# A change to a kernel

A Trainium2 kernel in Tile for eight cores. Each change is traced through the code before it is run; then its result is given, and at the end why.

## The inputs

From the reference program:

~~~python
D_MODEL = 1024
BATCH = 1
SEQ = 1024
DEPTH = 1
CHUNK = 64
CONV_WIDTH = 512
CONV_GROUPS = 8
CONV_TAPS = 3
N_HEADS = 8
HEAD_DIM = 64
ATTN_WIDTH = N_HEADS * HEAD_DIM
D_FF = 4 * D_MODEL
Q_BLOCK = 128
N_MOD = 6
EPS = 1e-6
IN_COLS = 3 * CONV_WIDTH + 3 * ATTN_WIDTH + 2 * D_MODEL
kernel_name = "hybrid_shortconv_stickbreaking_block"
_drawn_inputs = setup_float32
def setup_float32(seed: int = 0) -> dict:
    key = jax.random.key(0)
    ks = jax.random.split(key, 16)
    f32 = jnp.float32
    L, D = DEPTH, D_MODEL
    def nrm(k, shape, fan_in):
        return jax.random.normal(k, shape, f32) * (fan_in ** -0.5)
    def gain(k):
        return 1.0 + 0.05 * jax.random.normal(k, (L, D), f32)
    return {
        "x": jax.random.normal(ks[0], (BATCH, SEQ, D), f32),
        "c": jax.random.normal(ks[1], (BATCH, D), f32),
        "w_ada": nrm(ks[2], (L, D, N_MOD * D), D) * 0.5,
        "b_ada": 0.01 * jax.random.normal(ks[3], (L, N_MOD * D), f32),
        "g_pre_mix": gain(ks[4]),
        "g_post_mix": gain(ks[5]),
        "g_pre_mlp": gain(ks[6]),
        "g_post_mlp": gain(ks[7]),
        "w_in": nrm(ks[8], (L, D, IN_COLS), D),
        "conv_w": nrm(ks[9], (L, CONV_TAPS, CONV_WIDTH), CONV_TAPS),
        "w_proj_conv": nrm(ks[10], (L, CONV_WIDTH, D), CONV_WIDTH),
        "w_proj_attn": nrm(ks[11], (L, ATTN_WIDTH, D), ATTN_WIDTH),
        "w_out": nrm(ks[12], (L, D, D), D),
        "w_mlp_in": nrm(ks[13], (L, D, D_FF), D),
        "w_mlp_out": nrm(ks[14], (L, D_FF, D), D_FF),
    }
def setup_float32(seed=0):
    import zlib
    import numpy as np
    out = dict(_drawn_inputs(seed))
    spreads = {}
    factors = {'b_ada': 3.55, 'g_post_mlp': 2.777}
    for name, (base, spread) in spreads.items():
        noise = np.random.default_rng([zlib.crc32(name.encode()), seed]).standard_normal(out[name].shape)
        drawn = base * np.exp(spread * noise) if base else spread * noise
        out[name] = __import__('jax').numpy.asarray(drawn.astype(out[name].dtype))
    for name, factor in factors.items():
        out[name] = (out[name] * factor).astype(out[name].dtype)
    return out
def setup_inputs():
    return {k: jnp.asarray(v).astype(jnp.bfloat16) for k, v in setup_float32(0).items()}
~~~

## The kernel

This version passes the check below. Parts that the changes do not touch are left out, as marked.

~~~python
from contextlib import ExitStack
import numpy as np
from concourse import mybir, bass
import concourse.tile as tile
from concourse.libnrt import PhysicalAddress, get_dma_mask_from_physical, logical_to_physical_core_id
ACT = mybir.ActivationFunctionType
ALU = mybir.AluOpType
AX = mybir.AxisListType
BF = mybir.dt.bfloat16
F32 = mybir.dt.float32
ET = mybir.EngineType
G8 = [list(range(8))]
SH = ("core_a", "core_b", "hbm")
EPS = 1e-6
NEG = 30000.0
# ... lines 16 to 18 left out
        "w_ada": (None, SH, None),
        "c": (None, SH),
        "conv_w": (None, None, SH),
    }
def _consts():
    j = np.arange(128)[:, None]
    m = np.arange(128)[None, :]
    ident = (j == m).astype(np.float32)
    ntri = -(j >= m).astype(np.float32)
    nones = -np.ones((128, 128), np.float32)
    mask = np.where(j >= m, -NEG, 0.0).astype(np.float32)
    return np.concatenate([ident, ntri, nones, mask], axis=1).astype(mybir.dt.np(BF))
def _parity():
    r = np.arange(8)[:, None] % 2
    return np.repeat(r, 128, axis=1).astype(np.float32).astype(mybir.dt.np(BF))
def kernel(tc, ins, outs):
    nc = tc.nc
    x_in = ins["x"][0]
    out = outs[0][0]
    pid = nc.partition_id()
    es = ExitStack()
    with es:
        sb = es.enter_context(tc.sbuf_pool(name="sb", bufs=1))
        ps = es.enter_context(tc.psum_pool(name="ps", bufs=1))
        es1 = ExitStack()
        s1 = es1.enter_context(tc.sbuf_pool(name="s1", bufs=1))
        es.enter_context(tc.manual_schedule(engines={ET.PE, ET.Activation, ET.DVE, ET.Pool, ET.SP}))
        def mm_tile(name):
            return ps.tile([128, 512], F32, name=name, tag="mm", bufs=2)
        def zz_tile(name):
            return ps.tile([128, 512], F32, name=name, tag="zz", bufs=4)
        def tp_tile(name):
            return ps.tile([128, 8, 128], BF, name=name, tag="tp", bufs=1)
        def acc_tile(name):
            return ps.tile([128, 512], F32, name=name, tag="acc", bufs=1)
        def small(name, n=1, dt=F32):
            return sb.tile([128, n], dt, name=name)
        xr = sb.tile([128, 1024], BF, name="xr")
        nc.sync.dma_start(out=xr[:], in_=x_in)
        cT = small("cT", 1, BF)
        nc.scalar.dma_start(out=cT[:], in_=ins["c"][:, :].rearrange("b p -> p b"))
        wada = s1.tile([128, 6144], BF, name="wada")
        wa_in = ins["w_ada"][0]
        nc.scalar.dma_start(out=wada[:, 0:2048], in_=wa_in[:, 0:2048])
        cst = sb.tile([128, 512], BF, name="cst")
        ctab = nc.inline_tensor(_consts(), name="consts_tab")
        ptab = nc.inline_tensor(_parity(), name="parity_tab")
        nc.sync.dma_start(out=cst[:], in_=ctab[:])
        ident = cst[:, 0:128]
        ntri = cst[:, 128:256]
        nones = cst[:, 256:384]
        maskb = cst[:, 384:512]
        prm = s1.tile([128, 128], BF, name="prm")
        nc.vector.memset(prm[:], 0.0)
        prm2 = s1.tile([128, 128], BF, name="prm2")
        nc.vector.memset(prm2[:], 0.0)
        w_in = ins["w_in"][0]
        wraw = s1.tile([128, 8, 640], BF, name="wraw")
        gates = []
        def wcol(s):
            d = nc.sync.dma_start(out=wraw[:, :, 64 * s:64 * s + 64], in_=w_in[:, bass.ds(pid * 64 + 512 * s, 64)].rearrange("(k p) n -> p k n", p=128))
            while gates:
                after(d, gates.pop(), "gate")
        wcol(3)
        nc.sync.dma_start(out=prm[0:48, :], in_=ins["b_ada"][0].rearrange("(j p) -> j p", p=128))
        nc.sync.dma_start(out=prm[48:56, :], in_=ins["g_pre_mix"][0].rearrange("(j p) -> j p", p=128))
        wcol(4)
        wcol(2)
        wcol(5)
        chain = []
        def hold():
            gates.append(nc.gpsimd.nop())
        def after(d, inst, why):
            tc.add_manual_dep(d.ins, inst.ins.name, mybir.DependencyInfo(mybir.DependencyClass.Sync, mybir.DependencyReason.DATA), reason=why)
        def bulk(dst, src):
            d = nc.sync.dma_start(out=dst, in_=src)
            while gates:
                after(d, gates.pop(), "gate")
            if len(chain) >= 2:
                after(d, chain[-2], "throttle")
# ... lines 99 to 108 stand in the diff
        hTb = s1.tile([128, 8, 4, 128], BF, name="hTb")
        tG = sb.tile([128, 8, 2, 128], BF, name="tG")
# ... lines 111 to 126 stand in the diff
        xp = tp_tile("xp")
        xT = s1.tile([128, 8, 128], BF, name="xT")
        for k in range(8):
            nc.tensor.transpose(xp[:, k, :], xh[:, k * 128:(k + 1) * 128], ident)
        nc.vector.tensor_copy(xT[:, 0:4, :], xp[:, 0:4, :])
        nc.scalar.copy(xT[:, 4:8, :], xp[:, 4:8, :])
        msA = small("msA", 16)
        nc.vector.tensor_copy(msA[:], mpA[:, 0:16])
        prmT_ps = mm_tile("prmT_ps")
        nc.tensor.matmul(prmT_ps[:, 0:128], lhsT=prm[:], rhs=ident, start=True, stop=True)
        prmT = small("prmT", 128)
        nc.vector.tensor_copy(prmT[:], prmT_ps[:, 0:128])
        cs = ExitStack()
        cc = cs.enter_context(tc.collective(replica_groups=G8, shared_outs=[mgA[:], hTa[:], hTb[:], mgB[:], tG[:], Ec[:], Ea[:]], sems=7))
        sA, sXa, sXb, sB, sC, sAt, sG = cc.sems
        iA = cc.remote_dma_broadcast_einops(mgA[:], msA[:], remote_sem=sA, repeat="R p f -> S p R f")
        iXa = cc.remote_dma_broadcast_einops(hTa[:].rearrange("p r k t -> p r (k t)"), xT[:, 0:4, :].rearrange("p k t -> p (k t)"), remote_sem=sXa, repeat="R p f -> S p R f")
        iXb = cc.remote_dma_broadcast_einops(hTb[:].rearrange("p r k t -> p r (k t)"), xT[:, 4:8, :].rearrange("p k t -> p (k t)"), remote_sem=sXb, repeat="R p f -> S p R f")
        hold()
        cc.wait_inc(sA, iA, acquire=[mgA[:]])
        keep_warm(12)
        def mod_sum(mg, lo, n, nm):
            md = small("md" + nm, n)
            nc.vector.tensor_reduce(md[:], mg[:].rearrange("p r j -> p j r"), axis=AX.X, op=ALU.add)
            nc.vector.tensor_tensor(md[:], md[:], prmT[:, lo:lo + n], ALU.add)
            return md
        md1 = mod_sum(mgA, 0, 16, "a")
        gs1 = small("gs1", 8)
        nc.vector.scalar_tensor_tensor(gs1[:], md1[:, 8:16], 1.0, prmT[:, 48:56], ALU.add, ALU.mult)
        sh1 = small("sh1", 8, BF)
        nc.vector.tensor_copy(sh1[:], md1[:, 0:8])
# ... lines 158 to 166 stand in the diff
            wscale(k, 128, 384, act=(k % 4 == 2))
        dsp = small("dsp")
        nc.scalar.activation(dsp[:], mhalf[:], ACT.Softplus)
        wcol(0)
        wcol(1)
        nc.sync.dma_start(out=wraw[:, :, 384:640], in_=w_in[:, bass.ds(pid * 256 + 3072, 256)].rearrange("(k p) n -> p k n", p=128))
        nc.sync.dma_start(out=prm2[0:8, :], in_=ins["g_pre_mlp"][0].rearrange("(j p) -> j p", p=128))
        nc.sync.dma_start(out=prm2[8:16, :], in_=ins["g_post_mix"][0].rearrange("(j p) -> j p", p=128))
        nc.sync.dma_start(out=prm2[16:24, :], in_=ins["g_post_mlp"][0].rearrange("(j p) -> j p", p=128))
        for i in range(2):
            nc.sync.dma_start(out=prm2[32:35, 64 * i:64 * i + 64], in_=ins["conv_w"][0])
        nc.sync.dma_start(out=prm2[36:37, :], in_=ptab[bass.ds(pid, 1), :])
        bulk(wada[:, 2048:4096], wa_in[:, 2048:4096])
        bulk(wada[:, 4096:6144], wa_in[:, 4096:6144])
        wpc = sb.tile([128, 4, 1024], BF, name="wpc")
        wpa = sb.tile([128, 4, 1024], BF, name="wpa")
        wo = sb.tile([128, 8, 1024], BF, name="wo")
        for dst, nm in ((wpc, "w_proj_conv"), (wpa, "w_proj_attn")):
            for h in range(2):
                bulk(dst[:, 2 * h:2 * h + 2, :], ins[nm][0][256 * h:256 * (h + 1), :].rearrange("(s p) n -> p s n", p=128))
        for h in range(4):
            bulk(wo[:, 2 * h:2 * h + 2, :], ins["w_out"][0][256 * h:256 * (h + 1), :].rearrange("(k p) n -> p k n", p=128))
        w1 = ins["w_mlp_in"][0]
        w2 = ins["w_mlp_out"][0]
        NG = 8
        wis, wos = [], []
        def load_group(g, pool, bufs):
            a = pool.tile([128, 8, 512], BF, name="wi", tag="w8", bufs=bufs)
            b = pool.tile([128, 4, 1024], BF, name="wmo", tag="w8", bufs=bufs)
            for h in range(2):
                bulk(a[:, 4 * h:4 * h + 4, :], w1[512 * h:512 * (h + 1), g * 512:(g + 1) * 512].rearrange("(k p) n -> p k n", p=128))
            for h in range(2):
                bulk(b[:, 2 * h:2 * h + 2, :], w2[g * 512 + 256 * h:g * 512 + 256 * (h + 1), :].rearrange("(k p) n -> p k n", p=128))
            wis.append(a)
# ... lines 201 to 211 stand in the diff
            nc.vector.tensor_copy(bias[:, gs[0]:gs[-1] + 1], pb[:, gs[0]:gs[-1] + 1])
        def hx(k, c):
            t = hTa if k < 4 else hTb
            return t[:, 4 * c:4 * c + 4, k % 4, :]
        def proj(p, g, c, ks):
            for k in ks:
                nc.tensor.matmul(p[:], lhsT=wt[:, k, g * 128:(g + 1) * 128], rhs=hx(k, c), start=(k == 0), stop=(k == 7))
        qT = s1.tile([64, 1024], BF, name="qT")
        kT = s1.tile([64, 1024], BF, name="kT")
        vT = s1.tile([128, 1024], BF, name="vT")
        vN = s1.tile([128, 8, 128], BF, name="vN")
        bS = s1.tile([128, 512], BF, name="bS")
        uS = s1.tile([128, 1024], BF, name="uS")
        vc = s1.tile([128, 514], BF, name="vc")
        nc.vector.memset(vc[0:64, 0:2], 0.0)
        H = [slice(0, 512), slice(512, 1024)]
# ... lines 228 to 238 stand in the diff
            nc.vector.tensor_scalar(vT[64:128, H[c]], p2[c][64:128, :], bias[64:128, 2:3], None, ALU.add)
        for c in range(2):
            proj(p1[c], 1, c, range(4, 8))
            nc.scalar.activation(qT[:, H[c]], p1[c][64:128, :], ACT.Identity, bias=bq[64:128, :], scale=0.125)
            proj(p2[c], 2, c, range(4, 8))
            nc.vector.tensor_scalar(kT[:, H[c]], p2[c][0:64, :], bias[0:64, 2:3], None, ALU.add)
# ... lines 245 to 275 stand in the diff
                nc.tensor.matmul(mpB[:, j:j + 1], lhsT=wada[:, (16 + j) * 128:(17 + j) * 128], rhs=cT[:], start=True, stop=True)
            nc.vector.tensor_copy(msB[:], mpB[:, 0:32])
            incs["B"] = cc.remote_dma_broadcast_einops(mgB[:], msB[:], remote_sem=sB, repeat="R p f -> S p R f")
            cc.wait_inc(sB, incs["B"], acquire=[mgB[:]])
        p0 = [None, None]
# ... lines 281 to 295 stand in the diff
            yb = s1.tile([128, 512], BF, name="yb")
            nc.vector.tensor_scalar(ya[:], vc[:, 2:514], prmT2[:, 34:35], None, ALU.mult)
            nc.vector.scalar_tensor_tensor(yb[:], vc[:, 1:513], prmT2[:, 33:34], ya[:], ALU.mult, ALU.add)
            nc.vector.scalar_tensor_tensor(ya[:], vc[:, 0:512], prmT2[:, 32:33], yb[:], ALU.mult, ALU.add)
            nc.vector.tensor_tensor(yb[:], ya[:], bS[:], ALU.mult)
            for c in range(2):
                P = slice(64 * c, 64 * c + 64)
                nc.vector.tensor_scalar(oC[0:64, H[c]], yb[P, :], m_even[P, :], None, ALU.mult)
# ... lines 304 to 313 stand in the diff
                if n == 0:
                    pgs[c, i] = mm_tile("pg")
                proj(pgs[c, i], 3 + i, c, range(2 * n, 2 * n + 2))
                if n == 3:
                    tanhs.append((c, i))
                    if phase["exp"]:
                        flush_tanh()
            return run
        def flush_tanh():
            while tanhs:
                c, i = tanhs.pop(0)
                nc.scalar.activation(tg[:, 4 * c:4 * c + 4, i, :], pgs[c, i][:].rearrange("p (s t) -> p s t", s=4), ACT.Tanh, bias=bg[:, i:i + 1], scale=0.5)
# ... lines 326 to 342 stand in the diff
            for h in range(2):
                p = mm_tile("pv")
# ... lines 345 to 352 stand in the diff
                if fillers:
# ... lines 354 to 361 stand in the diff
            p = zz_tile("pz")
            lo = qlo(i, c)
            diag = i >= 4 * c
            nc.tensor.matmul(p[:, lo:512], lhsT=kT[:, i * 128:(i + 1) * 128], rhs=qT[:, c * 512 + lo:(c + 1) * 512], start=True, stop=not diag)
            if diag:
                nc.tensor.matmul(p[:, lo:lo + 128], lhsT=ident, rhs=maskb, start=False, stop=True)
            s = s1.tile([128, 512], BF, name="sp", tag="sp", bufs=8)
            nc.scalar.activation(s[:, lo:512], p[:, lo:512], ACT.Softplus)
            zs[i, c], sp[i, c] = p, s
            last = 4 * c + 3
            if i == last - 1:
                Ss[i, c] = sp[last, c]
            elif i < last - 1:
                S = s1.tile([128, 512], BF, name="S", tag="S", bufs=6)
                l1, l2 = qlo(i + 1, c), qlo(i + 2, c)
                if l2 > l1:
                    nc.vector.tensor_copy(S[:, l1:l2], sp[i + 1, c][:, l1:l2])
                nc.vector.tensor_tensor(S[:, l2:512], Ss[i + 1, c][:, l2:512], sp[i + 1, c][:, l2:512], ALU.add)
                Ss[i, c] = S
        def tri(i, c):
            p = zs[i, c]
            lo = qlo(i, c)
            last = 4 * c + 3
            nc.tensor.matmul(p[:, lo:512], lhsT=ntri, rhs=sp[i, c][:, lo:512], start=False, stop=(i == last), skip_group_check=True)
            if i < last:
                l1 = qlo(i + 1, c)
                nc.tensor.matmul(p[:, l1:512], lhsT=nones, rhs=Ss[i, c][:, l1:512], start=False, stop=True, skip_group_check=True)
            a = s1.tile([128, 512], BF, name="aT", tag="aT", bufs=4)
            nc.scalar.activation(a[:, lo:512], p[:, lo:512], ACT.Exp)
            ats[i, c] = a
        def av(i, c):
            lo = qlo(i, c)
            if i == 4 * c + 3:
                po[c] = acc_tile("po")
                nc.tensor.matmul(po[c][:], lhsT=zcol[:], rhs=cst[:], start=True, stop=False)
            nc.tensor.matmul(po[c][:, lo:512], lhsT=vN[:, i, :], rhs=ats[i, c][:, lo:512], start=False, stop=(i == 0))
            if i == 0:
                nc.vector.tensor_copy(oS[:, H[c]], po[c][:])
# ... lines 400 to 436 stand in the diff
        flush_tanh()
        cc.wait_inc(sC, incs["C"], acquire=[Ec[:]])
        cc.wait_inc(sAt, iAt, acquire=[Ea[:]])
        iG = cc.remote_dma_broadcast_einops(tG[:].rearrange("p r i t -> p r (i t)"), tg[:].rearrange("p s i t -> p s (i t)"), remote_sem=sG, rearrange="R p S f -> S p R f")
        cc.wait_inc(sG, iG, acquire=[tG[:]])
# ... lines 442 to 452 stand in the diff
        for g in range(2, 7):
            load_group(g, s2, 10)
        def ymm(E, w, h):
            p = zz_tile("py")
            for m in range(4):
                for s in range(4):
                    nc.tensor.matmul(p[:, m * 128:(m + 1) * 128], lhsT=w[:, s, (4 * h + m) * 128:(4 * h + m + 1) * 128], rhs=E[:, s, :], start=(s == 0), stop=(s == 3))
            return p
        m1 = s2.tile([128, 2, 512], BF, name="m1")
        m2 = s2.tile([128, 2, 512], BF, name="m2")
        mT = s2.tile([128, 8, 128], BF, name="mT")
        pyc = [ymm(Ec2, wpc, h) for h in range(2)]
        pya = [ymm(Ea2, wpa, h) for h in range(2)]
        def r3(ap):
            return ap.rearrange("p (k t) -> p k t", k=4)
        def gate(h, i):
            return tG[:, 4 * i + 2 * h:4 * i + 2 * h + 2, :, :].rearrange("p r j t -> p (r j) t")
        for h in range(2):
            nc.vector.scalar_tensor_tensor(r3(m1[:, h, :]), gate(h, 0), 1.0, r3(pyc[h][:]), ALU.add, ALU.mult)
        for h in range(2):
            nc.vector.scalar_tensor_tensor(r3(m2[:, h, :]), gate(h, 1), 1.0, r3(pya[h][:]), ALU.add, ALU.mult)
# ... lines 474 to 491 stand in the diff
        def sqc(h):
            nc.scalar.activation(jk[:], um[:, H[h]], ACT.Square, scale=1.0 / 32.0, accum_out=sqC[:, h:h + 1])
        def umf(h):
            nc.vector.tensor_tensor(um[:, H[h]], pm[h][:], r1[:, H[h]], ALU.mult)
        def sqb(h):
            nc.vector.scalar_tensor_tensor(jk2[:], um[:, H[h]], 2.0 / 1024.0, xr[:, H[h]], ALU.mult, ALU.mult, accum_out=sqB[:, h:h + 1])
# ... lines 498 to 506 stand in the diff
        nc.gpsimd.tensor_tensor(rm[:], sA_[:], mhalf[:], ALU.pow)
        nc.vector.tensor_tensor(tB[:], sqB[:, 0:1], sqB[:, 1:2], ALU.add)
# ... lines 509 to 521 stand in the diff
            for k in range(4 * h, 4 * h + 4):
                nc.tensor.transpose(hp[h][:, k, :], xh2[:, k * 128:(k + 1) * 128], ident)
            for k in range(4 * h, 4 * h + 4):
                if h == 1:
# ... lines 526 to 583 stand in the diff
~~~

## The check

Each version is built for the chip and then run in the instruction-level simulator with its race detector on. The run must end, and the outputs must be finite and agree with the reference within bounds. A version can fail by a data race, a semaphore race, a deadlock, NaN or inf, wrong values, a read of memory that it has not written, or a refusal by the build. The simulator fills memory that was never written with NaN and refuses most reads of bytes that still belong to an earlier tile. Tile gives a tile its slot at its first write; tiles of one tag take their slots in the order in which the code first writes them, while other ready work may be reordered; a deadlock over slots is found when the kernel is built.

## Change 1, to the kernel above

~~~diff
--- before.py
+++ after.py
@@ -99,10 +99,10 @@
             chain.append(d)
         mhalf = small("mhalf")
         nc.gpsimd.memset(mhalf[:], -0.5)
-        def rsqrt(r, m):
-            e = sb.tile([128, 1], F32, name="rse", tag="rse", bufs=4)
-            nc.gpsimd.tensor_scalar(e[:], m[:], EPS, None, ALU.add)
-            nc.gpsimd.tensor_tensor(r[:], e[:], mhalf[:], ALU.pow)
+        zcol = small("zcol", 128, BF)
+        nc.vector.memset(zcol[:], 0.0)
+        ones = small("ones", 128, BF)
+        nc.gpsimd.memset(ones[:], 1.0)
         mgA = sb.tile([128, 8, 16], F32, name="mgA")
         mgB = sb.tile([128, 8, 32], F32, name="mgB")
         hTa = s1.tile([128, 8, 4, 128], BF, name="hTa")
@@ -111,16 +111,23 @@
         Ec = sb.tile([128, 8, 128], BF, name="Ec")
         Ea = sb.tile([128, 8, 128], BF, name="Ea")
         junk = s1.tile([128, 1024], BF, name="junk")
-        ssx = small("ssx")
-        nc.scalar.activation(junk[:], xr[:], ACT.Square, scale=1.0 / 32.0, accum_out=ssx[:])
+        ssh = small("ssh", 2)
+        ssxe = small("ssxe")
         rsx = small("rsx")
-        rsqrt(rsx, ssx)
+        nc.scalar.activation(junk[:, 0:512], xr[:, 0:512], ACT.Square, scale=1.0 / 32.0, accum_out=ssh[:, 0:1])
+        nc.vector.scalar_tensor_tensor(junk[:, 512:1024], xr[:, 512:1024], 1.0 / 1024.0, xr[:, 512:1024], ALU.mult, ALU.mult, accum_out=ssh[:, 1:2])
+        nc.gpsimd.tensor_scalar(ssxe[:], ssh[:, 0:1], ssh[:, 1:2], EPS, ALU.add, ALU.add)
+        nc.gpsimd.tensor_tensor(rsx[:], ssxe[:], mhalf[:], ALU.pow)
         xh = s1.tile([128, 1024], BF, name="xh")
         nc.vector.tensor_scalar(xh[:], xr[:], rsx[:], None, ALU.mult)
         def keep_warm(n, w=512):
             warm = acc_tile("warm")
             for _ in range(n):
-                nc.tensor.matmul(warm[:, 0:w], lhsT=ident, rhs=cst[:, 0:w], start=True, stop=True)
+                if w <= 128:
+                    nc.tensor.matmul(warm[:, 0:w], lhsT=zcol[:], rhs=zcol[:, 0:w], start=True, stop=True)
+                else:
+                    nc.tensor.matmul(warm[:, 0:w], lhsT=ident, rhs=cst[:, 0:w], start=True, stop=True)
+        keep_warm(32, 128)
         mpA = mm_tile("mpA")
         for j in range(16):
             nc.tensor.matmul(mpA[:, j:j + 1], lhsT=wada[:, j * 128:(j + 1) * 128], rhs=cT[:], start=True, stop=True)
@@ -158,9 +165,11 @@
         cc.wait_inc(sXa, iXa, acquire=[hTa[:]])
         cc.wait_inc(sXb, iXb, acquire=[hTb[:]])
         wt = s1.tile([128, 8, 640], BF, name="wt")
-        def wscale(k, lo, hi, act=False):
+        def wscale(k, lo, hi, act=False, pool=False):
             if act:
                 nc.scalar.activation(wt[:, k, lo:hi], wraw[:, k, lo:hi], ACT.Copy, scale=gs1[:, k:k + 1])
+            elif pool:
+                nc.gpsimd.tensor_scalar(wt[:, k, lo:hi], wraw[:, k, lo:hi], gs1[:, k:k + 1], None, ALU.mult)
             else:
                 nc.vector.tensor_scalar(wt[:, k, lo:hi], wraw[:, k, lo:hi], gs1[:, k:k + 1], None, ALU.mult)
         for k in range(8):
@@ -201,11 +210,11 @@
             wos.append(b)
         load_group(0, sb, 4)
         load_group(1, sb, 4)
-        pb = mm_tile("pb")
         bias = small("bias", 5)
         bq = small("bq")
         bg = small("bg", 2)
         def biasmm(gs):
+            pb = acc_tile("pb")
             for g in gs:
                 for k in range(8):
                     nc.tensor.matmul(pb[:, g:g + 1], lhsT=wraw[:, k, g * 128:(g + 1) * 128], rhs=sh1[:, k:k + 1], start=(k == 0), stop=(k == 7))
@@ -228,11 +237,16 @@
         p1 = [None, None]
         p2 = [None, None]
         for c in range(2):
-            p1[c], p2[c] = zz_tile("p1"), zz_tile("p2")
+            mk = zz_tile if c == 0 else mm_tile
+            p1[c], p2[c] = mk("p1"), mk("p2")
             proj(p1[c], 1, c, range(0, 4))
             proj(p2[c], 2, c, range(0, 4))
         biasmm([1, 2])
         nc.vector.tensor_scalar(bq[:], bias[:, 1:2], 0.125, None, ALU.mult)
+        for k in range(8):
+            wscale(k, 0, 128, pool=True)
+        for k in range(8):
+            wscale(k, 384, 640, pool=True)
         def u_evac(c):
             nc.vector.tensor_scalar(uS[64:128, H[c]], p1[c][0:64, :], bias[0:64, 1:2], None, ALU.add)
         def v_evac(c):
@@ -245,31 +259,24 @@
             if c == 0:
                 u_evac(0)
                 v_evac(0)
-        u_evac(1)
-        v_evac(1)
         prmT2_ps = tp_tile("prmT2_ps")
         nc.tensor.transpose(prmT2_ps[:, 0, :], prm2[:], ident)
         prmT2 = small("prmT2", 128)
-        nc.vector.tensor_copy(prmT2[:], prmT2_ps[:, 0, :])
         m_odd = prmT2[:, 36:37]
         m_even = small("m_even")
-        nc.vector.tensor_scalar(m_even[:], m_odd, -1.0, 1.0, ALU.mult, ALU.add)
-        for k in range(8):
-            wscale(k, 0, 128)
-        ones = small("ones", 128, BF)
-        nc.vector.memset(ones[:], 1.0)
         oC = s1.tile([128, 1024], BF, name="oC")
         tg = s1.tile([128, 8, 2, 128], BF, name="tg")
         msB = small("msB", 32)
         incs = {}
         tanhs = []
         phase = {"exp": False}
-        def f_vp():
+        def vN_make(c):
             vp = tp_tile("vp")
-            for t in range(8):
+            for t in range(4 * c, 4 * c + 4):
                 nc.tensor.transpose(vp[:, t, 0:64], vT[64:128, t * 128:(t + 1) * 128], ident[64:128, 64:128])
-            nc.vector.tensor_scalar(vN[:, :, 0:64], vp[:, :, 0:64], m_even[:], None, ALU.mult)
-            nc.vector.tensor_scalar(vN[:, :, 64:128], vp[:, :, 0:64], m_odd, None, ALU.mult)
+            ts = slice(4 * c, 4 * c + 4)
+            nc.vector.tensor_scalar(vN[:, ts, 0:64], vp[:, ts, 0:64], m_even[:], None, ALU.mult)
+            nc.vector.tensor_scalar(vN[:, ts, 64:128], vp[:, ts, 0:64], m_odd, None, ALU.mult)
         def f_modb():
             mpB = mm_tile("mpB")
             for j in range(32):
@@ -281,15 +288,13 @@
         def f_p0(c, n):
             def run():
                 if n == 0:
-                    p0[c] = mm_tile("p0")
+                    p0[c] = acc_tile("p0") if c == 0 else mm_tile("p0")
                 proj(p0[c], 0, c, range(2 * n, 2 * n + 2))
-                if n == 3:
-                    P = slice(64 * c, 64 * c + 64)
-                    nc.vector.scalar_tensor_tensor(vc[P, 2:514], p0[c][64:128, :], bias[64:128, 0:1], uS[64:128, H[c]], ALU.add, ALU.mult)
-                    nc.vector.tensor_scalar(bS[P, :], p0[c][0:64, :], bias[0:64, 0:1], None, ALU.add)
-                    if c == 1:
-                        conv_taps()
             return run
+        def p0_evac(c):
+            P = slice(64 * c, 64 * c + 64)
+            nc.vector.scalar_tensor_tensor(vc[P, 2:514], p0[c][64:128, :], bias[64:128, 0:1], uS[64:128, H[c]], ALU.add, ALU.mult)
+            nc.vector.tensor_scalar(bS[P, :], p0[c][0:64, :], bias[0:64, 0:1], None, ALU.add)
         def conv_taps():
             nc.vector.tensor_copy(vc[64:128, 0:2], vc[0:64, 512:514])
             ya = s1.tile([128, 512], BF, name="ya")
@@ -304,10 +309,8 @@
                 nc.vector.tensor_scalar(oC[64:128, H[c]], yb[P, :], m_odd[P, :], None, ALU.mult)
             incs["C"] = cc.remote_dma_broadcast_einops(Ec[:], oC[:].rearrange("p (s f) -> p s f", s=8), remote_sem=sC, rearrange="R p S f -> S p R f")
         def f_wg():
-            biasmm([3, 4])
+            biasmm([0, 3, 4])
             nc.vector.tensor_scalar(bg[:], bias[:, 3:5], 0.5, None, ALU.mult)
-            for k in range(8):
-                wscale(k, 384, 640)
         pgs = {}
         def f_pg(c, i, n):
             def run():
@@ -326,17 +329,18 @@
         Ds = []
         mods = []
         gs2 = small("gs2", 8)
-        vcol2 = small("vcol2", 8)
+        vcols = []
         def modvecs():
             md2 = mod_sum(mgB, 16, 32, "b")
             nc.vector.scalar_tensor_tensor(gs2[:], md2[:, 16:24], 1.0, prmT2[:, 0:8], ALU.add, ALU.mult)
             for lo, gcol, sc in ((0, 8, 0.5), (24, 16, 1.0)):
                 v = small("v%d" % gcol, 8)
                 nc.vector.scalar_tensor_tensor(v[:], md2[:, lo:lo + 8], sc, prmT2[:, gcol:gcol + 8], ALU.mult, ALU.mult)
-                D = s1.tile([128, 8, 128], BF, name="D", tag="D", bufs=2)
-                for j in range(8):
-                    nc.vector.tensor_scalar(D[:, j, :], ident, v[:, j:j + 1], None, ALU.mult)
-                Ds.append(D)
+                vcols.append(v)
+            D = s1.tile([128, 8, 128], BF, name="D")
+            for j in range(8):
+                nc.vector.tensor_scalar(D[:, j, :], ident, vcols[0][:, j:j + 1], None, ALU.mult)
+            Ds.append(D)
             mods.append(md2)
         def bvec(D, nm):
             r = sb.tile([128, 1024], F32, name="r" + nm)
@@ -345,8 +349,7 @@
                 nc.tensor.matmul(p[:], lhsT=ones[:], rhs=D[:, 4 * h:4 * h + 4, :].rearrange("p a b -> p (a b)"), start=True, stop=True)
                 nc.vector.tensor_copy(r[:, H[h]], p[:])
             return r
-        fillers = [f_vp, lambda: biasmm([0])] + [f_p0(c, n) for c in range(2) for n in range(4)]
-        fillers += [f_modb, f_wg]
+        fillers = [f_p0(c, n) for c in range(2) for n in range(4)]
         fillers += [f_pg(c, i, n) for c in range(2) for i in range(2) for n in range(4)]
         def fill(n):
             for _ in range(n):
@@ -354,8 +357,6 @@
                     fillers.pop(0)()
         sp, Ss, zs, ats, po = {}, {}, {}, {}, {}
         oS = s1.tile([128, 1024], BF, name="oS")
-        zcol = small("zcol", 128, BF)
-        nc.vector.memset(zcol[:], 0.0)
         def qlo(i, c):
             return max(0, 128 * (i - 4 * c))
         def zt(i, c):
@@ -400,37 +401,49 @@
         P1 = [(i, 0) for i in (3, 2, 1, 0)]
         P2 = [(i, 1) for i in (7, 6, 5, 4)]
         P3 = [(i, 1) for i in (3, 2, 1, 0)]
-        for t in P1:
+        def exp_on(on):
+            phase["exp"] = on
+            if on:
+                flush_tanh()
+        for t in P1[:2]:
             zt(*t)
-        fill(4)
+        f_wg()
+        for t in P1[2:]:
+            zt(*t)
+        nc.vector.tensor_copy(prmT2[:], prmT2_ps[:, 0, :])
+        nc.vector.tensor_scalar(m_even[:], m_odd, -1.0, 1.0, ALU.mult, ALU.add)
+        v_evac(1)
+        u_evac(1)
+        fill(3)
         for t in P1:
             tri(*t)
-        phase["exp"] = True
-        fill(6)
-        phase["exp"] = False
-        for t, u in zip(P1, P2):
+        vN_make(0)
+        fill(2)
+        p0_evac(0)
+        for n, (t, u) in enumerate(zip(P1, P2)):
             av(*t)
             zt(*u)
-        fill(5)
+        vN_make(1)
+        fill(4)
+        p0_evac(1)
         for t in P2:
             tri(*t)
-        phase["exp"] = True
-        flush_tanh()
-        fill(6)
-        phase["exp"] = False
-        for t, u in zip(P2, P3):
+        exp_on(True)
+        f_modb()
+        fill(4)
+        exp_on(False)
+        for n, (t, u) in enumerate(zip(P2, P3)):
             av(*t)
             zt(*u)
+            if n == 1:
+                conv_taps()
+        fill(3)
+        for t in P3:
+            tri(*t)
+            exp_on(True)
             fill(1)
         modvecs()
-        fill(1)
         for t in P3:
-            tri(*t)
-            phase["exp"] = True
-            flush_tanh()
-            fill(1)
-        for t in P3:
-            fill(1)
             av(*t)
         iAt = cc.remote_dma_broadcast_einops(Ea[:], oS[:].rearrange("p (s f) -> p s f", s=8), remote_sem=sAt, rearrange="R p S f -> S p R f")
         fill(100)
@@ -442,11 +455,12 @@
         cs.close()
         Ec2 = sb.tile([128, 4, 128], BF, name="Ec2")
         Ea2 = sb.tile([128, 4, 128], BF, name="Ea2")
-        for e2, e in ((Ec2, Ec), (Ea2, Ea)):
+        def pair_sum(e2, e):
             ev = e[:].rearrange("p (s two) f -> p s two f", two=2)
             nc.vector.tensor_tensor(e2[:], ev[:, :, 0, :], ev[:, :, 1, :], ALU.add)
+        pair_sum(Ec2, Ec)
         r1 = bvec(Ds[0], "1")
-        r2 = bvec(Ds[1], "2")
+        pair_sum(Ea2, Ea)
         sh2 = mods[0][:, 8:16]
         es1.close()
         s2 = es.enter_context(tc.sbuf_pool(name="s2", bufs=1, reuse_waits="tile"))
@@ -474,18 +488,15 @@
             nc.vector.tensor_tensor(mT[:, 4 * h:4 * h + 4, :], r3(m1[:, h, :]), r3(m2[:, h, :]), ALU.add)
         jk = s2.tile([128, 512], BF, name="jk")
         pm = [mm_tile("pm") for _ in range(2)]
-        for kh in range(2):
-            for h in range(2):
-                for k in range(4 * kh, 4 * kh + 4):
-                    nc.tensor.matmul(pm[h][:], lhsT=mT[:, k, :], rhs=wo[:, k, H[h]], start=(k == 0), stop=(k == 7))
+        for h in range(2):
+            for k in range(8):
+                nc.tensor.matmul(pm[h][:], lhsT=mT[:, k, :], rhs=wo[:, k, H[h]], start=(k == 0), stop=(k == 7))
         um = s2.tile([128, 1024], F32, name="um", tag="um")
         x1 = s2.tile([128, 1024], F32, name="x1")
         jk2 = s2.tile([128, 512], BF, name="jk2")
         sqA = small("sqA", 2)
         sqB = small("sqB", 2)
         sqC = small("sqC", 2)
-        ssxe = small("ssxe")
-        nc.vector.tensor_scalar(ssxe[:], ssx[:], EPS, None, ALU.add)
         sA_, rm, rx, tC, tB = (small(n) for n in ("sA_", "rm", "rx", "tC", "tB"))
         def sqa(h):
             nc.scalar.activation(jk[:], pm[h][:], ACT.Square, scale=0.5 / 32.0, accum_out=sqA[:, h:h + 1])
@@ -498,9 +509,9 @@
         sqa(0)
         umf(0)
         sqb(0)
+        sqc(0)
         sqa(1)
         umf(1)
-        sqc(0)
         sqc(1)
         sqb(1)
         nc.gpsimd.tensor_scalar(sA_[:], sqA[:, 0:1], sqA[:, 1:2], EPS, ALU.add, ALU.add)
@@ -509,13 +520,15 @@
         nc.vector.tensor_scalar(tC[:], sqC[:, 0:1], sqC[:, 1:2], rm[:], ALU.add, ALU.mult)
         nc.vector.tensor_scalar(tC[:], tC[:], tB[:], rm[:], ALU.add, ALU.mult)
         nc.vector.tensor_scalar(tC[:], tC[:], ssxe[:], EPS, ALU.add, ALU.max)
+        umr = s2.tile([128, 512], F32, name="umr")
+        nc.scalar.activation(umr[:], um[:, H[0]], ACT.Copy, scale=rm[:])
+        nc.gpsimd.tensor_tensor(x1[:, H[0]], umr[:], xr[:, H[0]], ALU.add)
         nc.gpsimd.tensor_tensor(rx[:], tC[:], mhalf[:], ALU.pow)
+        nc.vector.scalar_tensor_tensor(x1[:, H[1]], um[:, H[1]], rm[:], xr[:, H[1]], ALU.mult, ALU.add)
         keep_warm(13)
         xh2 = s2.tile([128, 1024], BF, name="xh2")
         hp = [tp_tile("hp"), ps.tile([128, 8, 128], BF, name="hp2", tag="zz", bufs=4)]
         h2T = s2.tile([128, 8, 128], BF, name="h2T")
-        for h in range(2):
-            nc.vector.scalar_tensor_tensor(x1[:, H[h]], um[:, H[h]], rm[:], xr[:, H[h]], ALU.mult, ALU.add)
         nc.scalar.activation(xh2[:, H[0]], x1[:, H[0]], ACT.Copy, scale=rx[:])
         nc.vector.tensor_scalar(xh2[:, H[1]], x1[:, H[1]], rx[:], None, ALU.mult)
         for h in range(2):
@@ -526,58 +539,83 @@
                     nc.vector.tensor_scalar(h2T[:, k, :], hp[h][:, k, :], gs2[:, k:k + 1], sh2[:, k:k + 1], ALU.mult, ALU.add)
                 else:
                     nc.scalar.activation(h2T[:, k, :], hp[h][:, k, :], ACT.Identity, bias=sh2[:, k:k + 1], scale=gs2[:, k:k + 1])
-        pf = [mm_tile("pf") for _ in range(2)]
-        ffs = []
-        def mlp_in(g):
+        pT = [[mm_tile("pT0") for _ in range(2)], [zz_tile("pT1") for _ in range(2)]]
+        for w in range(2):
+            for h in range(2):
+                nc.tensor.matmul(pT[w][h][:, 0:256], lhsT=zcol[:], rhs=cst[:, 0:256], start=True, stop=False)
+        ffs = {}
+        def mlp_in(g, w):
             p = zz_tile("pff")
             for j in range(4):
                 for k in range(8):
-                    nc.tensor.matmul(p[:, j * 128:(j + 1) * 128], lhsT=wis[g][:, k, j * 128:(j + 1) * 128], rhs=h2T[:, k, :], start=(k == 0), stop=(k == 7))
-            rl = s2.tile([128, 512], BF, name="rl", tag="rl", bufs=2)
-            nc.scalar.activation(rl[:], p[:], ACT.Relu)
-            f = s2.tile([128, 512], BF, name="ff", tag="ff", bufs=2)
+                    nc.tensor.matmul(p[:, j * 64:(j + 1) * 64], lhsT=wis[g][:, k, j * 128:(j + 1) * 128], rhs=h2T[:, k, 64 * w:64 * w + 64], start=(k == 0), stop=(k == 7))
+            rl = s2.tile([128, 256], BF, name="rl", tag="rl", bufs=2)
+            nc.scalar.activation(rl[:], p[:, 0:256], ACT.Relu)
+            f = s2.tile([128, 256], BF, name="ff", tag="ff", bufs=3)
             nc.vector.tensor_tensor(f[:], rl[:], rl[:], ALU.mult)
-            ffs.append(f)
-        def mlp_out(g):
-            for j in range(4):
-                for h in range(2):
-                    nc.tensor.matmul(pf[h][:], lhsT=ffs[g][:, j * 128:(j + 1) * 128], rhs=wos[g][:, j, H[h]], start=(g == 0 and j == 0), stop=(g == NG - 1 and j == 3))
-        mlp_in(0)
-        for g in range(1, NG):
-            if g == 2:
+            ffs[g, w] = f
+        def mlp_out(g, w):
+            f = ffs[g, w]
+            for m in range(8):
+                for j in range(4):
+                    nc.tensor.matmul(pT[w][m // 4][:, (m % 4) * 64:(m % 4 + 1) * 64], lhsT=wos[g][:, j, m * 128:(m + 1) * 128], rhs=f[:, j * 64:(j + 1) * 64], start=False, stop=(g == NG - 1 and j == 3), skip_group_check=True)
+        res = s2.tile([128, 1024], BF, name="res")
+        outr = out.rearrange("(r p) f -> p r f", p=128)
+        sqT = {}
+        oU = {}
+        def tail_evac(w):
+            sqT[w] = s2.tile([128, 2, 256], BF, name="sqT", tag="sqT", bufs=2)
+            oU[w] = s2.tile([128, 2, 4, 64], BF, name="oU", tag="oU", bufs=2)
+            for h in range(2):
+                nc.scalar.activation(sqT[w][:, h, :], pT[w][h][:, 0:256], ACT.Square, scale=1.0 / 32.0)
+            for h in (1, 0):
+                nc.vector.tensor_tensor(oU[w][:, h], pT[w][h][:, 0:256].rearrange("p (m t) -> p m t", m=4), vcols[1][:, 4 * h:4 * h + 4].unsqueeze(2).to_broadcast([128, 4, 64]), ALU.mult)
+        def tail_send(w):
+            P = slice(64 * w, 64 * w + 64)
+            st = acc_tile("st")
+            tpt = tp_tile("tpt")
+            for h in (1, 0):
+                for m in range(4):
+                    nc.tensor.transpose(tpt[P, 4 * h + m, :], oU[w][:, h, m, :], ident)
+            for m in range(8):
+                nc.tensor.matmul(st[P, 0:1], lhsT=sqT[w][:, m // 4, (m % 4) * 64:(m % 4 + 1) * 64], rhs=ones[:, 0:1], start=(m == 0), stop=(m == 7))
+            rf = small("rf%d" % w)
+            sf = small("sf%d" % w)
+            nc.vector.tensor_scalar(sf[P, :], st[P, 0:1], EPS, None, ALU.add)
+            nc.gpsimd.tensor_tensor(rf[P, :], sf[P, :], mhalf[P, :], ALU.pow)
+            for h in range(2):
+                nc.vector.scalar_tensor_tensor(res[P, H[h]], tpt[P, 4 * h:4 * h + 4, :].rearrange("p m t -> p (m t)"), rf[P, :], x1[P, H[h]], ALU.mult, ALU.add)
+            nc.sync.dma_start(out=outr[P, 0, :], in_=res[P, :])
+            for arm in tc.SwitchCoreId([ET.Pool, ET.SP], n=256):
+                me = arm.logical % 8
+                base = arm.logical - me
+                root = logical_to_physical_core_id(base, arm.pa.node_id, trn_type="TRN2")
+                tgt = PhysicalAddress.from_phys(root)
+                mask = get_dma_mask_from_physical(arm.pa.phys, tgt.phys)
+                if me == 0:
+                    cf.wait_entry_barrier(synchronizes=[fin[0][:], fin[1][:]])
+                    inc = sum(bin(get_dma_mask_from_physical(logical_to_physical_core_id(base + r, arm.pa.node_id, trn_type="TRN2"), tgt.phys)).count("1") for r in range(1, 8))
+                    for h in range(2):
+                        cf.wait_inc(cf.sems[2 * w + h], inc, acquire=[fin[h][P]])
+                        nc.sync.dma_start(out=outr[P, 1:8, H[h]], in_=fin[h][P, 1:8, :])
+                else:
+                    for h in range(2):
+                        cf.remote_dma(fin[h][P, me, :], res[P, H[h]], remote_sem=cf.sems[2 * w + h], pid=tgt.pnc, routing_id=tgt.rid, dma_engine_mask=mask)
+        A, B = 0, 1
+        units = [(0, A), (1, A), (2, A), (0, B), (3, A), (1, B), (4, A), (2, B), (5, A), (3, B), (6, A), (4, B), (7, A), (5, B), (6, B), (7, B)]
+        mlp_in(*units[0])
+        for n in range(1, 16):
+            mlp_in(*units[n])
+            if n == 14:
+                tail_send(A)
+            mlp_out(*units[n - 1])
+            if units[n - 1] == (0, B):
                 load_group(7, sb, 4)
-            mlp_in(g)
-            mlp_out(g - 1)
-        mlp_out(NG - 1)
-        uf = s2.tile([128, 1024], F32, name="uf", tag="um")
-        res = s2.tile([128, 1024], BF, name="res")
-        for h in range(2):
-            nc.vector.tensor_tensor(uf[:, H[h]], pf[h][:], r2[:, H[h]], ALU.mult)
-        sqf = small("sqf", 2)
-        for h in range(2):
-            nc.scalar.activation(jk[:], pf[h][:], ACT.Square, scale=1.0 / 32.0, accum_out=sqf[:, h:h + 1])
-        fin = [sb.tile([128, 8, 512], BF, name="fin", tag="w8", bufs=4) for _ in range(2)]
-        cf = es.enter_context(tc.collective(replica_groups=G8, shared_outs=[fin[0][:], fin[1][:]], sems=2))
-        rf = small("rf")
-        sf = small("sf")
-        nc.gpsimd.tensor_scalar(sf[:], sqf[:, 0:1], sqf[:, 1:2], EPS, ALU.add, ALU.add)
-        nc.gpsimd.tensor_tensor(rf[:], sf[:], mhalf[:], ALU.pow)
-        outr = out.rearrange("(r p) f -> p r f", p=128)
-        for h in range(2):
-            nc.vector.scalar_tensor_tensor(res[:, H[h]], uf[:, H[h]], rf[:], x1[:, H[h]], ALU.mult, ALU.add)
-            nc.sync.dma_start(out=outr[:, 0, H[h]], in_=res[:, H[h]])
-        for arm in tc.SwitchCoreId([ET.Pool, ET.SP], n=256):
-            me = arm.logical % 8
-            base = arm.logical - me
-            root = logical_to_physical_core_id(base, arm.pa.node_id, trn_type="TRN2")
-            tgt = PhysicalAddress.from_phys(root)
-            mask = get_dma_mask_from_physical(arm.pa.phys, tgt.phys)
-            if me == 0:
-                cf.wait_entry_barrier(synchronizes=[fin[0][:], fin[1][:]])
-                inc = sum(bin(get_dma_mask_from_physical(logical_to_physical_core_id(base + r, arm.pa.node_id, trn_type="TRN2"), tgt.phys)).count("1") for r in range(1, 8))
-                for h in range(2):
-                    cf.wait_inc(cf.sems[h], inc, acquire=[fin[h][:]])
-                    nc.sync.dma_start(out=outr[:, 1:8, H[h]], in_=fin[h][:, 1:8, :])
-            else:
-                for h in range(2):
-                    cf.remote_dma(fin[h][:, me, :], res[:, H[h]], remote_sem=cf.sems[h], pid=tgt.pnc, routing_id=tgt.rid, dma_engine_mask=mask)
+            if units[n - 1] == (1, B):
+                fin = [sb.tile([128, 8, 512], BF, name="fin", tag="w8", bufs=4) for _ in range(2)]
+                cf = es.enter_context(tc.collective(replica_groups=G8, shared_outs=[fin[0][:], fin[1][:]], sems=4))
+            if units[n - 1] == (7, A):
+                tail_evac(A)
+        mlp_out(*units[15])
+        tail_evac(B)
+        tail_send(B)
~~~

### Trace

1. Hunks in order.
- 99: `rsqrt` goes; `zcol`, `ones` are made early.
- 111: the sum of squares is split over ACT and DVE into `ssh`, `ssxe`; `keep_warm(32, 128)` uses tag `acc`.
- 158: `wscale` gains a Pool arm.
- 201: `pb` moves from one shared `mm` tile to an `acc` tile made inside each `biasmm` call.
- 228: `p1[1]`, `p2[1]` move to `mm`; Pool scales `wt` columns 0:128 and 384:640.
- 245: evacuations and `prmT2` copies move; `vN_make(c)` halves `f_vp`.
- 281, 304: `p0[0]` moves to `acc`; `p0_evac` is split out; `f_wg` runs `biasmm([0, 3, 4])`.
- 326 to 400: `vcols`, one `D`, a new attention order.
- 442 to 509: `pair_sum`, no `r2`, loop order, `umr`.
- 526: the MLP is in two token halves, with transposed outputs in `pT`, a new tail and four semaphores in `cf`.

2. Early statistics. `ssh[:, 0:1]` is written by ACT and `ssh[:, 1:2]` by DVE; Pool reads both from SBUF. The halves of `junk` are disjoint. `zcol` is memset before `keep_warm(32, 128)`. Each new name has a writer before its first reader.

3. Pool `wscale`: `wt`, `wraw` and `gs1` are all SBUF, so the Trainium skill's ban on GpSimd touching PSUM is respected. Columns 0:128 and 384:640 of `wraw` come from `wcol(0)`, `wcol(1)` and the 256-column DMA, which are issued earlier. Tile tracks the read after the write.

4. `biasmm` now does `pb = acc_tile("pb")` per call, and then for g in gs writes `pb[:, g:g + 1]`. The unchanged line after the loop is `nc.vector.tensor_copy(bias[:, gs[0]:gs[-1] + 1], pb[:, gs[0]:gs[-1] + 1])`. First call, gs = [1, 2]: columns 1 and 2 are written and 1:3 are read. That closes exactly.

5. Second call, from `f_wg`: gs = [0, 3, 4]. The matmuls write columns 0, 3 and 4 of a new tile. The copy has gs[0] = 0 and gs[-1] + 1 = 5, so it reads `pb[:, 0:5]`. Question: who writes columns 1 and 2 of this tile? Only `pb[:, g:g + 1]` writes it, for g = 0, 3, 4. The eight k trips touch one column each, with N = 1, and no memset precedes them.

6. Could the older contents cover it? Tag `acc` has one slot, so the second `pb` takes the bank of the first `pb`. No other `acc` tile appears in the printed lines between them. The bytes of columns 1 and 2 therefore still belong to the first `pb`, a different tile. Their values would equal the earlier biases, so finite and right numbers would come out of a bare chip. `start=(k == 0)` clears bits and not data, by the Trainium skill's PSUM page. Ownership is the matter here: the check refuses most reads of bytes that still belong to an earlier tile. The old calls [0], [1, 2], [3, 4] were contiguous and drew on one tile, so the range copy was exact there.

7. Does the build stop earlier on slots? Tag `mm`: `mpA` and `prmT_ps` have been copied out before `p1[1]`, `p2[1]`. Those two are held until `v_evac(1)`, `u_evac(1)`, which precede the first new `mm` tile, `p0[1]`, in the second fill. `p0[1]` is freed by `p0_evac(1)` before `mpB`; `pg(0,0)` keeps the other slot. `mpB` is copied before `pg(0,1)` needs its slot. `exp_on(True)` flushes the tanh reads of `pg(0,0)` and later of `pg(0,1)`, so `pg(1,0)` and `pg(1,1)` find slots.

8. Tag `acc`: first `pb`, second `pb`, `p0[0]`, freed by `p0_evac(0)` before `av(3, 0)` writes `po[0]`; `po[0]` is copied to `oS` at i = 0; `po[1]` opens at `av(7, 1)` and ends at `av(0, 1)`. `warm` and `st` come later. No cycle is seen.

9. Tag `zz`: `p1[0]`, `p2[0]` and two `pz` fill four slots. The third and fourth `pz` take the slots emptied by `u_evac(0)`, `v_evac(0)` and the `qT`, `kT` evacuations in the projection loop. P2 tiles reuse P1 slots after `tri`. At the tail, two `pT1` stay resident and `pff` rotates over the other two. Tag `tp`: `prmT2_ps` is copied before `vN_make(0)`, and `vp` is drained before the next one.

10. Tag `w8` in `sb`: groups 0 and 1 hold four slots. `load_group(7, sb, 4)` follows `mlp_out(0, B)`, the last use of group 0. `fin` follows `mlp_out(1, B)`, the last use of group 1. Group 7 is first used at units[12], well after its load. Tag `ff` has three buffers while at most two are live.

11. Tail. `pT[w][h][:, 0:256]` gets a zero matmul with start=True, and each later write has start=False over those 256 columns, so each sum accumulates. `tail_evac` reads just 0:256. `tail_send` writes and reads partitions P of `tpt`, `st`, `sf`, `rf`; both halves start at 0 or 64. Transposes of bf16 write whole rows of 128 elements at unit step. `cf.wait_entry_barrier` is issued twice on core 0; what the builder makes of the second call is not on the page, and no verdict rests on it. Four semaphores, indexed `2 * w + h`, keep the increments of the four transfers apart.

12. Order of the new reads around the fault: `f_wg` runs after the first two `zt` of P1, so its copy is reached long before any tail code. `v_evac(1)` and `u_evac(1)` then consume the rewritten `bias` columns 1 and 2, so the bad range is live as well as read.

13. Weighing. Slot traces show no build deadlock, and no race shows in the printed lines. The read of `pb[:, 1:3]` happens on every schedule and every core, with no writer in that tile. The forecast is that the simulator refuses this `tensor_copy` as a read of bytes not written by the current tile, ahead of anything in the tail.

Verdict before the run: it reads memory that it has not written, or goes out of bounds (chance of passing: 6 in 100).

### Result

The version read memory that it had not written, or went out of bounds.

~~~text
concourse.bass_interp.WorkerFailure: Worker process crashed during simulation: 1 (exit code 1), 2 (exit code 1), 3 (exit code 1), 4 (exit code 1), 5 (exit code 1), 6 (exit code 1), 7 (exit code 1), 8 (exit code 1)
Worker 1 raised RuntimeError: Attempt to read data for psum tensor pb_404 (id: 14) accessed memory that's potentially conflicting with
- pb_328 (line 53, id: 10)
(The other workers' errors are in this exception's `raised`, and on stderr.)
~~~

## Why change 1 failed

Another version passed the same check. Against the failing version:

~~~diff
--- before.py
+++ after.py
@@ -218,7 +218,9 @@
             for g in gs:
                 for k in range(8):
                     nc.tensor.matmul(pb[:, g:g + 1], lhsT=wraw[:, k, g * 128:(g + 1) * 128], rhs=sh1[:, k:k + 1], start=(k == 0), stop=(k == 7))
-            nc.vector.tensor_copy(bias[:, gs[0]:gs[-1] + 1], pb[:, gs[0]:gs[-1] + 1])
+            for lo, hi in ((0, 1), (1, 3), (3, 5)):
+                if lo in gs:
+                    nc.vector.tensor_copy(bias[:, lo:hi], pb[:, lo:hi])
         def hx(k, c):
             t = hTa if k < 4 else hTb
             return t[:, 4 * c:4 * c + 4, k % 4, :]
@@ -542,7 +544,7 @@
         pT = [[mm_tile("pT0") for _ in range(2)], [zz_tile("pT1") for _ in range(2)]]
         for w in range(2):
             for h in range(2):
-                nc.tensor.matmul(pT[w][h][:, 0:256], lhsT=zcol[:], rhs=cst[:, 0:256], start=True, stop=False)
+                nc.tensor.matmul(pT[w][h][:, 0:256], lhsT=zcol[:], rhs=cst[:, 0:256], start=True, stop=True)
         ffs = {}
         def mlp_in(g, w):
             p = zz_tile("pff")
~~~

The fault is the unchanged range copy `nc.vector.tensor_copy(bias[:, gs[0]:gs[-1] + 1], pb[:, gs[0]:gs[-1] + 1])` under a new call.

Change 1 makes `pb = acc_tile("pb")` inside `biasmm`, and `f_wg` calls `biasmm([0, 3, 4])`. That call writes columns 0, 3 and 4 but reads 0:5, so columns 1 and 2 have no writer in this tile. Tag `acc` has one slot. The bytes were last written by the `pb` of `biasmm([1, 2])`, and no other `acc` tile stands between. This matches the message: a read of `pb_404` meets `pb_328`.

The starting kernel was protected twice: one `pb` served every call, and the lists [1, 2], [0] and [3, 4] were contiguous.

The rule, from the check and the message, is that most reads, a `tensor_copy` among them, may not touch bytes that still belong to an earlier tile. The loop over `((0, 1), (1, 3), (3, 5))` with `if lo in gs` copies only written columns, so it cures the read. The other hunk, `stop=True` on the zero matmul of `pT`, touches no `pb` and has no part in this message.

On a chip (not run) the old biases would be copied again unchanged: by the Trainium skill's PSUM page, a starting matmul clears bits and not data. Only the checker objects.

The trace in hindsight. The forecast was right. Steps 5 and 6 decided it: 0:5 read, three columns written, one `acc` slot.

Step 7, "`exp_on(True)` flushes the tanh reads of `pg(0,0)`": at that call `tanhs` is empty. `f_pg` flushes them itself at n = 3, inside the following `fill(4)`, because `phase["exp"]` is then set.

Step 8, "`warm` and `st` come later": `keep_warm(32, 128)` and `keep_warm(12)` come before the first `pb`; only `keep_warm(13)` is later.

Step 11 left the second `cf.wait_entry_barrier` open. The passing version keeps both calls, which settles it for the check.

To carry over. When a change gives each call of a helper its own PSUM tile, or passes it a list with gaps, compare the columns that each call writes with the range its copy reads.
